# A change to a kernel

A Trainium2 kernel in Tile for eight cores. Each change is traced through the code before it is run; then its result is given, and at the end why.

## The inputs

From the reference program:

~~~python
D_MODEL = 1024
BATCH = 1
SEQ = 512
DEPTH = 1
GRID_W = 64
NA_HEADS = 16
NA_HEAD_DIM = 64
ATTN_W = NA_HEADS * NA_HEAD_DIM
WIN_R = 8
WIN_C = 16
SSD_EXPAND = 2
D_INNER = SSD_EXPAND * D_MODEL
SSD_HEAD_DIM = 64
SSD_HEADS = D_INNER // SSD_HEAD_DIM
SSD_GROUPS = 8
HEADS_PER_GROUP = SSD_HEADS // SSD_GROUPS
D_STATE = 128
CONV_K = 5
CHUNK = 128
CONV_CH = D_INNER + 2 * SSD_GROUPS * D_STATE
NORM_GROUP = D_INNER // SSD_GROUPS
D_FF = 4 * D_MODEL
N_BRANCH = 2
N_IN = 3 * ATTN_W + D_INNER + CONV_CH + 2 * SSD_HEADS + N_BRANCH * D_MODEL
DN_ALPHA = (2 * DEPTH) ** 0.25
DN_BETA = (8 * DEPTH) ** -0.25
LN_EPS = 1e-5
RMS_EPS = 1e-5
kernel_name = "hybrid_natten_ssd_deepnorm_encoder"
~~~

The reference program's inputs, by name, type and shape, before any split over the cores:

~~~text
x: bfloat16 [1, 512, 1024]
ln0_g: bfloat16 [1024]
ln0_b: bfloat16 [1024]
w_in: bfloat16 [1, 1024, 11328]
conv_w: bfloat16 [1, 5, 4096]
conv_b: bfloat16 [1, 4096]
a_log: bfloat16 [1, 2, 32]
dt_bias: bfloat16 [1, 2, 32]
d_skip: bfloat16 [1, 32]
ssd_norm_w: bfloat16 [1, 2048]
rpb: bfloat16 [1, 16, 15, 31]
w_attn_br: bfloat16 [1, 1024, 1024]
w_ssd_br: bfloat16 [1, 2048, 1024]
b_gate: bfloat16 [1, 2048]
w_o: bfloat16 [1, 1024, 1024]
ln1_g: bfloat16 [1, 1024]
ln1_b: bfloat16 [1, 1024]
w_ff1: bfloat16 [1, 1024, 4096]
w_ff2: bfloat16 [1, 4096, 1024]
ln2_g: bfloat16 [1, 1024]
ln2_b: bfloat16 [1, 1024]
~~~

## The kernel

This version passes the check below.

~~~python
import ml_dtypes
import numpy as np
from concourse import bass, mybir
from concourse.libnrt import (
    TRN2_NUM_CORES_PER_NODE as NODE,
    PhysicalAddress,
    get_dma_mask_from_physical,
    logical_to_physical_core_id,
)
BF = mybir.dt.bfloat16
F32 = mybir.dt.float32
AF = mybir.ActivationFunctionType
ALU = mybir.AluOpType
AX = mybir.AxisListType
ET = mybir.EngineType
RG = [list(range(8))]
ALPHA = 2.0 ** 0.25
EPS = 1e-5
ALL = ("core_a", "core_b", "hbm")
def input_shard_spec():
    return {
        "a_log": (None, None, ALL),
        "dt_bias": (None, None, ALL),
        "d_skip": (None, ALL),
        "ssd_norm_w": (None, ALL),
        "rpb": (None, ALL, None, None),
        "w_attn_br": (None, None, "hbm"),
        "w_ssd_br": (None, None, "hbm"),
        "w_o": (None, None, "hbm"),
        "w_ff1": (None, None, "hbm"),
        "w_ff2": (None, None, "hbm"),
    }
def _constants():
    p = np.arange(128)[:, None]
    f = np.arange(128)[None, :]
    parts = [p == f, p <= f, p >= f, p > f, p < f, p == 127 - f]
    out = [m.astype(np.float32) for m in parts]
    cq = 15 - np.arange(128)[:, None] % 16
    for base, w in ((0, 0), (16, 8), (48, 32)):
        c = base + cq
        start = np.clip(c - 8, 0, 48)
        cc = w + np.arange(32)[None, :]
        ok = (cc >= start) & (cc < start + 16)
        out.append(np.where(ok, 0.0, -1e30).astype(np.float32))
    return np.concatenate(out, axis=1).astype(ml_dtypes.bfloat16)
def _mask(arm, base, src, dst):
    ps = logical_to_physical_core_id((base + src) % NODE, arm.node_id_4, trn_type="TRN2")
    pd = logical_to_physical_core_id((base + dst) % NODE, arm.node_id_4, trn_type="TRN2")
    return get_dma_mask_from_physical(ps, pd), PhysicalAddress.from_phys(pd)
def kernel(tc, ins, outs):
    nc = tc.nc
    pid = nc.partition_id()
    x = ins["x"][0]
    out = outs[0][0]
    wv = ins["w_in"][0].rearrange("(k p) n -> p k n", p=128)
    V, S, G, T = nc.vector, nc.scalar, nc.gpsimd, nc.tensor
    with (
        tc.sbuf_pool(name="w", bufs=1) as wp,
        tc.sbuf_pool(name="a", bufs=1) as ap,
        tc.sbuf_pool(name="r", bufs=2) as rp,
        tc.psum_pool(name="ps", bufs=8) as pp,
        tc.tile_pool(name="dr", bufs=1, space=bass.MemoryType.DRAM) as dp,
    ):
        def ps(shape, dt=F32):
            return pp.tile(shape, dt, tag="ps", name="ps")
        def k1(shape, dt=BF):
            return ap.tile(shape, dt, tag="k1", name="k1", bufs=13)
        def k2(shape, dt=BF):
            return ap.tile(shape, dt, tag="k2", name="k2", bufs=12)
        def k4(shape, dt=BF):
            return ap.tile(shape, dt, tag="k4", name="k4", bufs=4)
        cst = ap.tile([128, 864], BF, name="cst")
        ident, U1, L1, GT, LT, flip = (cst[:, i * 128:(i + 1) * 128] for i in range(6))
        amask = cst[:, 768:864].rearrange("p (v c) -> p v c", v=3)
        xt = [k2([128, 1024]) for a in range(4)]
        vecA = ap.tile([16, 128], BF, name="vecA")
        vecC = ap.tile([6, 512], BF, name="vecC")
        vecB = ap.tile([18, 128], BF, name="vecB")
        cw, cb_ = ins["conv_w"][0], ins["conv_b"]
        def kp(a):
            return a.rearrange("(k p) -> k p", p=128)
        loads = tc.manual_schedule(engines={ET.SP, ET.Pool})
        loads.__enter__()
        for a in (0, 2, 1, 3):
            nc.sync.dma_start(out=xt[a][:], in_=x[a * 128:(a + 1) * 128, :])
        nc.sync.dma_start(out=cst[:], in_=nc.inline_tensor(_constants(), name="cst_tab")[:, :])
        nc.sync.dma_start(out=vecA[0:8, :], in_=kp(ins["ln0_g"]))
        nc.sync.dma_start(out=vecA[8:16, :], in_=kp(ins["ln0_b"]))
        w_ea = wp.tile([128, 8, 512], BF, tag="wea", name="w_ea")
        w_eb = wp.tile([128, 8, 676], BF, tag="web", name="w_eb")
        def wload(buf, lo, off, size, mul):
            t = buf[:, :, lo:lo + size]
            nc.sync.dma_start(out=t, in_=wv[:, :, bass.ds(pid * mul + off, size)])
            return t
        w_dt = wload(w_eb, 0, 9216, 36, 4)
        w_xs = wload(w_ea, 0, 5120, 256, 256)
        w_B = wload(w_ea, 256, 7168, 128, 128)
        for v_, r0, n in ((cw, 0, 5), (cb_, 5, 1)):
            nc.sync.dma_start(out=vecC[r0:r0 + n, 0:256], in_=v_[:, bass.ds(pid * 256, 256)])
            nc.sync.dma_start(
                out=vecC[r0:r0 + n, 256:512].rearrange("k (j q) -> k j q", j=2),
                in_=v_[:, 2048:4096].rearrange("k (j q) -> k j q", j=2)[:, :, bass.ds(pid * 128, 128)])
        abc = ap.tile([128, 2, 4], BF, name="abc")
        dbc = ap.tile([128, 2, 4], BF, name="dbc")
        skb = ap.tile([128, 4], BF, name="skb")
        nc.sync.dma_start(out=dbc[:], in_=ins["dt_bias"][0].partition_broadcast(128))
        nc.sync.dma_start(out=abc[:], in_=ins["a_log"][0].partition_broadcast(128))
        w_C = wload(w_ea, 384, 8192, 128, 128)
        w_v = wload(w_eb, 36, 2048, 128, 128)
        rs = dp.tile([2, 512], BF, name="rpbs")
        rflat = ins["rpb"][0].rearrange("h a b -> h (a b)")
        nc.sync.dma_start(out=rs[:, 16:481], in_=rflat)
        nc.sync.dma_start(out=rs[:, 0:16], in_=rflat[:, 0:16])
        nc.sync.dma_start(out=rs[:, 481:512], in_=rflat[:, 0:31])
        nc.sync.dma_start(out=skb[:], in_=ins["d_skip"][0].partition_broadcast(128))
        w_k = wload(w_eb, 164, 1024, 128, 128)
        w_q = wload(w_eb, 292, 0, 128, 128)
        toep = [ap.tile([128, 272], BF, name=f"toep{h}") for h in range(2)]
        w_z = wload(w_eb, 420, 3072, 256, 256)
        def own_half(v):
            return v[bass.ds((pid % 2) * 512, 512)].rearrange("(k p) -> k p", p=128)
        nc.sync.dma_start(out=vecB[0:4, :], in_=own_half(ins["ln1_g"][0]))
        nc.sync.dma_start(out=vecB[4:8, :], in_=own_half(ins["ln1_b"][0]))
        nc.sync.dma_start(out=vecB[8:10, :], in_=kp(ins["ssd_norm_w"][0]))
        for j in range(2):
            nc.sync.dma_start(out=vecB[10 + 4 * j:14 + 4 * j, :], in_=ins["b_gate"][0, bass.ds((pid % 2) * 512 + 1024 * j, 512)].rearrange("(k p) -> k p", p=128))
        w_g = wp.tile([128, 8, 2, 512], BF, tag="wg", name="w_g")
        for j in range(2):
            nc.sync.dma_start(out=w_g[:, :, j, :], in_=wv[:, :, bass.ds((pid % 2) * 512 + 9280 + 1024 * j, 512)])
        hTo = k2([128, 8, 128])
        w_ab = wp.tile([128, 8, 512], BF, name="w_ab")
        nc.sync.dma_start(out=w_ab[:], in_=ins["w_attn_br"][0].rearrange("(k p) n -> p k n", p=128))
        w_sb = wp.tile([128, 16, 512], BF, name="w_sb", tag="wsb")
        nc.sync.dma_start(out=w_sb[:], in_=ins["w_ssd_br"][0].rearrange("(k p) n -> p k n", p=128))
        def half_rows(w, n, pair, o=0, m=None):
            base = n - (pid % 2) * n if pair else (pid % 2) * n
            return w[bass.ds(base + o, m or n), :].rearrange("(k p) n -> p k n", p=128)
        w_o = wp.tile([128, 8, 512], BF, name="w_o")
        w_1 = [wp.tile([128, 8 if i < 2 else 4, 512], BF, name=f"w_1{i}") for i in range(4)]
        for q in range(2):
            nc.sync.dma_start(out=w_o[:, 4 * q:4 * q + 4, :], in_=half_rows(ins["w_o"][0], 512, q))
        def w1_half(i, q):
            return half_rows(ins["w_ff1"][0][:, i * 512:(i + 1) * 512], 512, q)
        def w2_rows(q, o):
            return half_rows(ins["w_ff2"][0], 2048, q, o * 512, 512)
        for q in range(2):
            for i in range(4 - 2 * q):
                nc.sync.dma_start(out=w_1[i][:, 4 * q:4 * q + 4, :], in_=w1_half(i, q))
        g2 = ap.tile([128, 512], BF, name="g2")
        b2 = ap.tile([128, 512], BF, name="b2")
        loads.__exit__(None, None, None)
        sched = tc.manual_schedule(engines={ET.PE, ET.Activation, ET.DVE, ET.Pool})
        sched.__enter__()
        ones = ap.tile([128, 128], BF, name="ones")
        wrm = ap.tile([128, 512], BF, name="wrm")
        V.memset(wrm[:], 0.0)
        V.memset(ones[:], 1.0)
        raws = [k1([128, 516]) for j in range(4)]
        for j in range(4):
            V.memset(raws[j][:, 0:2], 0.0)
            V.memset(raws[j][:, 514:516], 0.0)
        mhalf = ap.tile([128, 4], F32, name="mhalf")
        V.memset(mhalf[:], -0.5)
        qz = [k1([128, 4, 8, 16]) for h in range(2)]
        for h in range(2):
            V.memset(qz[h][64 * (1 - h):64 * (1 - h) + 64], 0.0)
        vecT = ap.tile([128, 16], F32, name="vecT")
        g0, b0 = vecT[:, 0:8], vecT[:, 8:16]
        vecU = ap.tile([128, 18], F32, name="vecU")
        g1, b1, nw = vecU[:, 0:4], vecU[:, 4:8], vecU[:, 8:10]
        half = ap.tile([128, 4, 6], F32, name="half")
        hbg = ap.tile([128, 8], F32, name="hbg")
        cvb = ap.tile([128, 4], F32, name="cvb")
        def small(n, name):
            return rp.tile([128, n], F32, name=name, bufs=4)
        def stats_dve(src):
            st = small(12, "st")
            for j in range(2):
                V.bn_stats(out=st[:, 6 * j:6 * j + 6], in_=src[:, j * 512:(j + 1) * 512])
            mv = small(2, "mv")
            V.bn_aggr(out=mv[:], in_=st[:])
            return mv[:, 0:1], mv[:, 1:2]
        def stats_act(src, junk):
            m, v = small(1, "sm"), small(1, "svr")
            S.activation(junk, src, AF.Identity, scale=1.0 / 1024, accum_out=m[:])
            nm = small(1, "nm")
            S.activation(nm[:], m[:], AF.Copy, scale=-1.0 / 32)
            S.activation(junk, src, AF.Square, scale=1.0 / 32, bias=nm[:], accum_out=v[:])
            return m[:], v[:]
        def rsqrt(var):
            ve = small(1, "ve")
            V.tensor_scalar(out=ve[:], in0=var, scalar1=EPS, scalar2=None, op0=ALU.add)
            rs_ = small(1, "rstd")
            G.tensor_tensor(out=rs_[:], in0=ve[:], in1=mhalf[:, 0:1], op=ALU.pow)
            return rs_[:]
        hT = ap.tile([128, 8, 512], BF, tag="k8", name="hT")
        xn = [k2([128, 1024]) for _ in range(4)]
        pst = [[ps([128, 4, 256], BF) for _ in range(2)] for hf in range(2)]
        def norm(a, m, r):
            V.tensor_scalar(out=xn[a][:], in0=xt[a][:], scalar1=m, scalar2=r, op0=ALU.subtract, op1=ALU.mult)
        def xpose(a):
            for k in range(8):
                T.transpose(pst[a // 2][k // 4][:, k % 4, (a % 2) * 128:(a % 2) * 128 + 128], xn[a][:, k * 128:(k + 1) * 128], ident)
        KO = (0, 4, 1, 5, 2, 6, 7, 3)
        def evac(hf, ks=(0, 4, 1, 5, 2, 6, 7, 3)):
            for k in ks:
                o, i = hT[:, k, hf * 256:(hf + 1) * 256], pst[hf][k // 4][:, k % 4, :]
                if k >= 3:
                    V.tensor_scalar(out=o, in0=i, scalar1=g0[:, k:k + 1], scalar2=b0[:, k:k + 1], op0=ALU.mult, op1=ALU.add)
                else:
                    S.activation(o, i, AF.Identity, bias=b0[:, k:k + 1], scale=g0[:, k:k + 1])
        def warm(n):
            pw = ps([128, 512])
            for _ in range(n):
                T.matmul(pw[:], lhsT=ident, rhs=cst[:, 0:512], start=True, stop=True)
        def warm0(n):
            for _ in range(n):
                T.matmul(pw[:], lhsT=wrm[:, 0:128], rhs=wrm[:], start=True, stop=True)
        m0_, v0_ = stats_dve(xt[0][:])
        r0_ = rsqrt(v0_)
        m2_, v2_ = stats_act(xt[2][:], xn[2][:])
        m3_, v3_ = stats_act(xt[3][:], xn[3][:])
        m1_, v1_ = stats_dve(xt[1][:])
        r1_ = rsqrt(v1_)
        norm(0, m0_, r0_)
        r2_ = rsqrt(v2_)
        pw = ps([128, 512])
        warm0(15)
        pvA = ps([128, 16], BF)
        T.transpose(pvA[:], vecA[:], ident[0:16, 0:16])
        V.tensor_copy(vecT[:], pvA[:])
        norm(1, m1_, r1_)
        norm(2, m2_, r2_)
        xpose(0)
        warm0(1)
        xpose(1)
        xpose(2)
        warm0(3)
        evac(0, (0, 4, 1, 5))
        r3_ = rsqrt(v3_)
        evac(0, (2, 6, 7))
        norm(3, m3_, r3_)
        evac(0, (3,))
        pdt = ps([128, 4, 36])
        def dtproj(c):
            for k in KO:
                T.matmul(pdt[:, c, :], lhsT=hT[:, k, c * 128:(c + 1) * 128], rhs=w_dt[:, k, :], start=(k == KO[0]), stop=(k == KO[-1]))
        def cproj(pr, j, lo, hi):
            for k in KO:
                lhs = w_xs[:, k, j * 128:(j + 1) * 128] if j < 2 else (w_B, w_C)[j - 2][:, k, :]
                T.matmul(pr[:, lo:hi], lhsT=lhs, rhs=hT[:, k, lo:hi], start=(k == KO[0]), stop=(k == KO[-1]))
        pr = [ps([128, 512]) for j in range(2)]
        xpose(3)
        evac(1)
        dtproj(0)
        dtproj(1)
        pvC = ps([128, 4, 6], BF)
        for j in range(4):
            T.transpose(pvC[:, j, :], vecC[:, j * 128:(j + 1) * 128], ident[0:6, 0:6])
        V.tensor_scalar(out=half[:], in0=pvC[:], scalar1=0.5, scalar2=None, op0=ALU.mult)
        V.tensor_scalar(out=cvb[:], in0=pvC[:, :, 5], scalar1=0.5, scalar2=None, op0=ALU.mult)
        cproj(pr[0], 0, 0, 256)
        cproj(pr[1], 1, 0, 256)
        for c in (2, 3):
            dtproj(c)
        cproj(pr[0], 0, 256, 512)
        cproj(pr[1], 1, 256, 512)
        draw = ap.tile([128, 4, 2, 4], F32, name="draw")
        for d in range(2):
            V.tensor_tensor(out=draw[:, :, d, :], in0=pdt[:, :, 32 * d:32 * d + 4], in1=dbc[:, d:d + 1, :].to_broadcast([128, 4, 4]), op=ALU.add)
        dab = ap.tile([128, 32], F32, name="dab")
        drf = draw[:].rearrange("p a b c -> p (a b c)")
        V.scalar_tensor_tensor(out=dab[:], in0=drf, scalar=-1.0, in1=drf, op0=ALU.mult, op1=ALU.max)
        def rawcopy(j, p_, f):
            f(raws[j][:, 2:514], p_[:])
        rawcopy(0, pr[0], V.tensor_copy)
        rawcopy(1, pr[1], V.tensor_copy)
        dex = ap.tile([128, 32], F32, name="dex")
        S.activation(dex[:], dab[:], AF.Exp, scale=-1.0)
        dln = ap.tile([128, 32], F32, name="dln")
        S.activation(dln[:], dex[:], AF.Ln, bias=1.0)
        aex = ap.tile([128, 8], F32, name="aex")
        S.activation(aex[:], abc[:].rearrange("p a b -> p (a b)"), AF.Exp)
        dg = {j: k2([128, 5, 128]) for j in (0, 2, 3)}
        def diag(j):
            for k in range(5):
                V.tensor_scalar(out=dg[j][:, k, :], in0=ident, scalar1=half[:, j, k:k + 1], scalar2=None, op0=ALU.mult)
        def pconv(j):
            acc, *ps_ = (k2([128, 512], F32) for _ in range(5))
            S.activation(acc[:], raws[j][:, 0:512], AF.Identity, scale=half[:, j, 0:1], bias=cvb[:, j:j + 1])
            for k in range(1, 5):
                S.activation(ps_[k - 1][:], raws[j][:, k:k + 512], AF.Copy, scale=half[:, j, k:k + 1])
                G.tensor_tensor(out=acc[:], in0=acc[:], in1=ps_[k - 1][:], op=ALU.add)
            return acc
        def ptanh(acc):
            th = rp.tile([128, 512], BF, name="th")
            S.activation(th[:], acc[:], AF.Tanh)
            return th, acc
        diag(0)
        for h in range(2):
            src = rs[h:h + 1, 0:1]
            nc.gpsimd.dma_start(
                out=toep[h][:, 0:265],
                in_=bass.AP(tensor=src.tensor, offset=src.offset, ap=[[31, 8], [1, 16], [1, 265]]))
        nc.gpsimd.dma_start(out=hTo[:], in_=hT[:, :, bass.ds((pid // 2) * 128, 128)])
        hTa = k1([128, 4, 128])
        nc.gpsimd.dma_start(out=hTa[:], in_=hT[:, bass.ds((pid % 2) * 4, 4), bass.ds((pid // 2) * 128, 128)])
        dt = ap.tile([128, 4, 8], F32, name="dt")
        V.scalar_tensor_tensor(out=dt[:].rearrange("p a b -> p (a b)"), in0=drf, scalar=0.0, in1=dln[:], op0=ALU.max, op1=ALU.add)
        adt = ap.tile([128, 4, 8], F32, name="adt")
        V.scalar_tensor_tensor(out=adt[:], in0=dt[:], scalar=-1.0, in1=aex[:].unsqueeze(1).to_broadcast([128, 4, 8]), op0=ALU.mult, op1=ALU.mult)
        adtb = ap.tile([128, 4, 8], BF, name="adtb")
        V.tensor_copy(out=adtb[:], in_=adt[:])
        sched.__exit__(None, None, None)
        sched = tc.manual_schedule(engines={ET.PE, ET.Activation, ET.Pool, ET.SP})
        sched.__enter__()
        acc1 = pconv(1)
        def segs(c):
            rf = rp.tile([128, 4, 128], BF, name="rf")
            rb = rp.tile([128, 4, 128], BF, name="rb")
            for h in range(4):
                V.tensor_scalar(out=rf[:, h, :], in0=U1, scalar1=adt[:, c, h:h + 1], scalar2=None, op0=ALU.mult)
                V.tensor_scalar(out=rb[:, h, :], in0=L1, scalar1=adt[:, c, 4 + h:5 + h], scalar2=None, op0=ALU.mult)
            return rf, rb
        wx = k4([128, 4, 4, 128])
        def segexp(c, rf, rb):
            pg = ps([128, 4, 128])
            T.matmul(pg[:], lhsT=GT, rhs=rf[:], start=True, stop=False)
            T.matmul(pg[:], lhsT=LT, rhs=rb[:], start=False, stop=True)
            S.activation(wx[:, c], pg[:], AF.Exp)
        act = [k1([128, 512]) for j in range(4)]
        pcs = {}
        def conv(j):
            pc = pcs[j] = ps([128, 512])
            for k in range(5):
                T.matmul(pc[:], lhsT=dg[j][:, k, :], rhs=raws[j][:, k:k + 512], start=(k == 0), stop=(k == 4))
            th = rp.tile([128, 512], BF, name="th")
            S.activation(th[:], pc[:], AF.Tanh, bias=cvb[:, j:j + 1])
            pl = rp.tile([128, 512], BF, name="pl")
            S.activation(pl[:], pc[:], AF.Identity, bias=cvb[:, j:j + 1])
            return th, pl
        def silu(j, th):
            V.scalar_tensor_tensor(out=act[j][:], in0=th[0][:], scalar=1.0, in1=th[1][:], op0=ALU.add, op1=ALU.mult)
        def proj(w):
            p_ = ps([128, 512])
            for k in range(8):
                T.matmul(p_[:], lhsT=w[:, k, :], rhs=hT[:, k, :], start=(k == 0), stop=(k == 7))
            return p_
        pB = ps([128, 512])
        cproj(pB, 2, 0, 512)
        rawcopy(2, pB, S.copy)
        r_ = segs(0)
        diag(2)
        th0 = conv(0)
        pC = ps([128, 512])
        cproj(pC, 3, 0, 512)
        rawcopy(3, pC, S.copy)
        diag(3)
        bias = [k2([128, 4, 8, 32]) for h in range(2)]
        for h in range(2):
            for j in range(4):
                m0, v_ = (16, 8, 8, 0)[j], (0, 1, 1, 2)[j]
                src = toep[h][:, m0:m0 + 1]
                win = bass.AP(tensor=src.tensor, offset=src.offset, ap=[list(src.ap[0]), [31, 8], [1, 32]])
                G.tensor_tensor(out=bias[h][:, j], in0=win, in1=amask[:, v_:v_ + 1, :].to_broadcast([128, 8, 32]), op=ALU.add)
        silu(0, th0)
        segexp(0, *r_)
        r_ = segs(1)
        th2 = conv(2)
        pdec = ps([128, 3, 4, 8])
        T.matmul(pdec[:, 0, :, 0:4], lhsT=GT, rhs=adtb[:, :, 0:4], start=True, stop=True)
        T.matmul(pdec[:, 0, :, 4:8], lhsT=LT, rhs=adtb[:, :, 4:8], start=True, stop=True)
        T.matmul(pdec[:, 1, :, 0:4], lhsT=U1, rhs=adtb[:, :, 0:4], start=True, stop=True)
        T.matmul(pdec[:, 1, :, 4:8], lhsT=L1, rhs=adtb[:, :, 4:8], start=True, stop=True)
        T.matmul(pdec[:, 2, :, :], lhsT=ones[:], rhs=adtb[:], start=True, stop=True)
        dec = ap.tile([128, 3, 4, 8], F32, name="dec")
        S.activation(dec[:], pdec[:], AF.Exp)
        segexp(1, *r_)
        th1 = ptanh(acc1)
        th3 = conv(3)
        silu(1, th1)
        silu(2, th2)
        r_ = segs(2)
        sdec = ap.tile([128, 4, 8], F32, name="sdec")
        V.tensor_tensor(out=sdec[:], in0=dec[:, 0], in1=dt[:], op=ALU.mult)
        pv = proj(w_v)
        pxt = ps([128, 4, 256], BF)
        for c in range(4):
            for j in range(2):
                T.transpose(pxt[:, c, j * 128:(j + 1) * 128], act[j][:, c * 128:(c + 1) * 128], ident)
        xtok = k2([128, 4, 4, 64])
        S.copy(xtok[:].rearrange("p a b c -> p (a b c)"), pxt[:].rearrange("p a b -> p (a b)"))
        segexp(2, *r_)
        r_ = segs(3)
        BT, CT = act[2], act[3]
        pbt = ps([128, 4, 128], BF)
        for c in range(4):
            T.transpose(pbt[:, c, :], BT[:, c * 128:(c + 1) * 128], ident)
        btok = k1([128, 4, 128])
        S.copy(btok[:], pbt[:])
        silu(3, th3)
        xd = k4([128, 4, 2, 4, 64])
        xs = k4([128, 4, 2, 4, 64])
        xk = k2([128, 4, 4, 64])
        for d in range(2):
            V.tensor_tensor(out=xs[:, :, d], in0=xtok[:], in1=sdec[:, :, 4 * d:4 * d + 4].unsqueeze(3).to_broadcast([128, 4, 4, 64]), op=ALU.mult)
        G.tensor_tensor(out=xk[:], in0=xtok[:], in1=skb[:].unsqueeze(1).unsqueeze(3).to_broadcast([128, 4, 4, 64]), op=ALU.mult)
        segexp(3, *r_)
        vW = k2([128, 4, 8, 32])
        WS = (0, 8, 24, 32)
        for j in range(4):
            i = pv[:].rearrange("p (r c) -> p r c", r=8)[:, :, WS[j]:WS[j] + 32]
            S.copy(vW[:, j], i)
        pk = proj(w_k)
        pcbm = ps([128, 4, 128])
        for c in range(4):
            T.matmul(pcbm[:, c, :], lhsT=BT[:, c * 128:(c + 1) * 128], rhs=CT[:, c * 128:(c + 1) * 128], start=True, stop=True)
        kT = k1([128, 8, 64])
        S.copy(kT[:].rearrange("p a b -> p (a b)"), pk[:])
        cbU = k1([128, 4, 128])
        cbL = k1([128, 4, 128])
        cbf = k1([128, 4, 128])
        S.copy(cbf[:], pcbm[:])
        V.tensor_tensor(out=cbU[:], in0=cbf[:], in1=U1.unsqueeze(1).to_broadcast([128, 4, 128]), op=ALU.mult)
        V.tensor_tensor(out=cbL[:], in0=cbf[:], in1=L1.unsqueeze(1).to_broadcast([128, 4, 128]), op=ALU.mult)
        hst = [k1([128, 2, 4, 64]) for _ in range(3)]
        def state(i):
            for d, c in ((0, i), (1, 3 - i)):
                pst_ = ps([128, 256])
                if i:
                    hd = rp.tile([128, 4, 64], BF, name=f"hd{d}")
                    V.tensor_tensor(out=hd[:], in0=hst[i - 1][:, d], in1=dec[:, 2, c, 4 * d:4 * d + 4].unsqueeze(2).to_broadcast([128, 4, 64]), op=ALU.mult)
                T.matmul(pst_[:], lhsT=btok[:, c, :], rhs=xs[:, c, d].rearrange("p a b -> p (a b)"), start=True, stop=(i == 0))
                if i:
                    T.matmul(pst_[:], lhsT=ident, rhs=hd[:].rearrange("p a b -> p (a b)"), start=False, stop=True)
                S.copy(hst[i][:, d].rearrange("p a b -> p (a b)"), pst_[:])
        szs = [ap.tile([128, 256], BF, name=f"sz{c}") for c in range(4)]
        def zproj(c):
            pz = ps([128, 256])
            for k in range(8):
                T.matmul(pz[:], lhsT=hT[:, k, c * 128:(c + 1) * 128], rhs=w_z[:, k, :], start=(k == 0), stop=(k == 7))
            tz = rp.tile([128, 256], BF, name="tz")
            S.activation(tz[:], pz[:], AF.Tanh, scale=0.5)
            zs[c] = tz, pz
        zs = {}
        def zmul(c):
            tz, pz = zs[c]
            V.scalar_tensor_tensor(out=szs[c][:], in0=tz[:], scalar=1.0, in1=pz[:], op0=ALU.add, op1=ALU.mult)
        ms, tmps = {}, {}
        def mix(c):
            m1 = rp.tile([128, 4, 128], BF, name="mf")
            m2 = rp.tile([128, 4, 128], BF, name="mb")
            V.tensor_tensor(out=m1[:], in0=wx[:, c], in1=cbU[:, c:c + 1, :].to_broadcast([128, 4, 128]), op=ALU.mult)
            V.tensor_tensor(out=m2[:], in0=wx[:, c], in1=cbL[:, c:c + 1, :].to_broadcast([128, 4, 128]), op=ALU.mult)
            ms[c] = m1, m2
        def dirs(c):
            return [d for d in range(2) if (d == 0 and c > 0) or (d == 1 and c < 3)]
        def yoff(c):
            po = ps([128, 2, 256])
            tmp = tmps[c] = rp.tile([128, 2, 4, 64], BF, name="tmpo")
            ds_ = dirs(c)
            for d in ds_:
                h_ = hst[c - 1] if d == 0 else hst[2 - c]
                T.matmul(po[:, d, :], lhsT=CT[:, c * 128:(c + 1) * 128], rhs=h_[:, d].rearrange("p a b -> p (a b)"), start=True, stop=True)
            d0, d1 = ds_[0], ds_[-1] + 1
            V.tensor_tensor(
                out=tmp[:, d0:d1].rearrange("p a b c -> p (a b) c"),
                in0=po[:, d0:d1, :].rearrange("p a (b c) -> p (a b) c", b=4),
                in1=dec[:, 1, c, 4 * d0:4 * d1].unsqueeze(2).to_broadcast([128, 4 * (d1 - d0), 64]), op=ALU.mult)
        ysrc = k4([128, 8, 2, 128])
        v2s, rrs = {}, {}
        def ychunk(c):
            mfc, mbc = ms[c]
            py = ps([128, 256])
            T.matmul(py[:], lhsT=ident, rhs=xk[:, c].rearrange("p a b -> p (a b)"), start=True, stop=False)
            for h in range(4):
                T.matmul(py[:, h * 64:(h + 1) * 64], lhsT=mfc[:, h, :], rhs=xd[:, c, 0, h, :], start=False, stop=False)
                T.matmul(py[:, h * 64:(h + 1) * 64], lhsT=mbc[:, h, :], rhs=xd[:, c, 1, h, :], start=False, stop=False)
            ds_ = dirs(c)
            for d in ds_:
                T.matmul(py[:], lhsT=ident, rhs=tmps[c][:, d].rearrange("p a b -> p (a b)"), start=False, stop=(d == ds_[-1]))
            v2 = v2s[c] = rp.tile([128, 256], BF, name="v2", bufs=3)
            V.tensor_tensor(out=v2[:], in0=szs[c][:], in1=py[:], op=ALU.mult)
            sq = rp.tile([128, 256], BF, tag="th", name="sq")
            ssq = small(1, "ssq")
            S.activation(sq[:], v2[:], AF.Square, accum_out=ssq[:])
            sv = small(1, "sv")
            V.tensor_scalar(out=sv[:], in0=ssq[:], scalar1=1.0 / 256, scalar2=4 * EPS, op0=ALU.mult, op1=ALU.add)
            rr = rrs[c] = small(1, "rr")
            G.tensor_tensor(out=rr[:], in0=sv[:], in1=mhalf[:, 0:1], op=ALU.pow)
        def yout(c):
            yn = rp.tile([128, 256], BF, name="yn")
            V.tensor_scalar(out=yn[:], in0=v2s[c][:], scalar1=rrs[c][:], scalar2=None, op0=ALU.mult)
            pyt = [ps([128, 128], BF) for _ in range(2)] if c == 3 else [ps([128, 2, 128], BF)]
            for j in range(2):
                T.transpose(pyt[j][:] if c == 3 else pyt[0][:, j, :], yn[:, j * 128:(j + 1) * 128], ident)
            for j in range(2):
                o = ysrc[:, 2 * c:2 * c + 2, j, :]
                i = (pyt[j][:].unsqueeze(1) if c == 3 else pyt[0][:, j:j + 1, :]).to_broadcast([128, 2, 128])
                if c == 2 or (c == 3 and j == 0):
                    S.activation(o, i, AF.Copy, scale=nw[:, j:j + 1])
                else:
                    V.tensor_scalar(out=o, in0=i, scalar1=nw[:, j:j + 1], scalar2=None, op0=ALU.mult)
        nmax = ap.tile([128, 2, 4], F32, name="nmax")
        den = ap.tile([128, 2, 4], F32, name="den")
        rden = ap.tile([128, 2, 4], F32, name="rden")
        Ps, pts = {}, {}
        def scores(h, jj):
            if jj == 0:
                Ps[h] = k2([128, 4, 256])
            P_ = Ps[h]
            psc = ps([128, 2, 256])
            T.matmul(psc[:], lhsT=flip, rhs=bias[h][:, 2 * jj:2 * jj + 2].rearrange("p a b c -> p a (b c)"), start=True, stop=False)
            for u in range(2):
                j = 2 * jj + u
                T.matmul(psc[:, u, :], lhsT=qz[h][:, j].rearrange("p a b -> p (a b)"), rhs=kT[:, :, WS[j]:WS[j] + 32], start=False, stop=(u == 1))
            V.tensor_reduce(out=nmax[:, h, 2 * jj:2 * jj + 2], in_=psc[:], axis=AX.X, op=ALU.max, negate=True)
            for u in range(2):
                j = 2 * jj + u
                S.activation(P_[:, j, :], psc[:, u, :], AF.Exp, bias=nmax[:, h, j:j + 1], accum_out=den[:, h, j:j + 1])
        def softmax(h, e=None):
            P_ = Ps[h]
            V.reciprocal(out=rden[:, h, :], in_=den[:, h, :])
            for j in range(4):
                if e is not None:
                    e.activation(P_[:, j, :], P_[:, j, :], AF.Copy, scale=rden[:, h, j:j + 1])
                else:
                    V.tensor_scalar(out=P_[:, j, :], in0=P_[:, j, :], scalar1=rden[:, h, j:j + 1], scalar2=None, op0=ALU.mult)
        def ptrans(h, e=None):
            ppt = ps([128, 8, 128], BF)
            for j in range(4):
                for u in range(2):
                    T.transpose(ppt[:, 2 * j + u, :], Ps[h][:, j, u * 128:(u + 1) * 128], ident)
            pts[h] = k2([128, 8, 128])
            if e == 0:
                return ppt
            (e.tensor_copy if e is not None else S.copy)(pts[h][:], ppt[:])
        def pvmm(h):
            for j in range(4):
                for u in range(2):
                    T.matmul(ppv[64 * h:64 * h + 64, j, :], lhsT=vt[:, 2 * j + u, 64 * h:64 * h + 64], rhs=pts[h][:, 2 * j + u, :], start=(u == 0), stop=(u == 1))
        def gate(j, us):
            if j not in pgs:
                pgs[j] = ps([128, 4, 128])
            for u in us:
                for k in range(8):
                    T.matmul(pgs[j][:, u, :], lhsT=w_g[:, k, j, u * 128:(u + 1) * 128], rhs=hTo[:, k, :], start=(k == 0), stop=(k == 7))
        def gate_act(j):
            for u in range(4):
                S.activation(sg[:, j, u, :], pgs[j][:, u, :], AF.Tanh, scale=0.5, bias=hbg[:, 4 * j + u:4 * j + u + 1])
        pgs = {}
        for d in range(2):
            G.tensor_tensor(out=xd[:, :, d], in0=xtok[:], in1=dt[:, :, 4 * d:4 * d + 4].unsqueeze(3).to_broadcast([128, 4, 4, 64]), op=ALU.mult)
        pq = proj(w_q)
        for h in range(2):
            S.activation(qz[h][64 * h:64 * h + 64], pq[64 * h:64 * h + 64, :].rearrange("p (r j c) -> p j r c", r=8, j=4), AF.Copy, scale=0.125)
        state(0)
        zproj(1)
        zproj(2)
        state(1)
        scores(0, 0)
        pvt = ps([128, 8, 128], BF)
        for j in range(4):
            for u in range(2):
                T.transpose(pvt[:, 2 * j + u, :], vW[:, j, 4 * u:4 * u + 4, :].rearrange("p a b -> p (a b)"), ident)
        vt = k2([128, 8, 128])
        V.tensor_copy(out=vt[:], in_=pvt[:])
        mix(1)
        zmul(1)
        scores(0, 1)
        state(2)
        yoff(1)
        yoff(2)
        zmul(2)
        mix(2)
        scores(1, 0)
        ychunk(1)
        scores(1, 1)
        ychunk(2)
        pvB = ps([128, 18], BF)
        T.transpose(pvB[:], vecB[:], ident[0:18, 0:18])
        V.tensor_copy(out=vecU[:], in_=pvB[:])
        zproj(0)
        yoff(0)
        mix(0)
        yoff(3)
        zmul(0)
        zproj(3)
        softmax(0, S)
        mix(3)
        sg = k2([128, 2, 4, 128])
        gate(1, (0,))
        ychunk(0)
        zmul(3)
        gate(1, (1,))
        ychunk(3)
        yout(1)
        yout(2)
        V.tensor_scalar(out=hbg[:], in0=vecU[:, 10:18], scalar1=0.5, scalar2=None, op0=ALU.mult)
        gate(1, (2,))
        softmax(1)
        ppt0 = ptrans(0, 0)
        ppv = ps([128, 4, 128])
        gate(1, (3,))
        yout(0)
        yout(3)
        S.copy(pts[0][:], ppt0[:])
        arec = ap.tile([128, 8, 128], BF, name="arec")
        yrec = ap.tile([128, 8, 256], BF, name="yrec")
        with tc.collective(replica_groups=RG, shared_outs=[yrec[:]], sems=1, stream="y") as cc:
            inc = cc.remote_dma_broadcast_einops(yrec[:], ysrc[:].rearrange("p s j c -> p s (j c)"), remote_sem=cc.sems[0], rearrange="R p S f -> S p R f")
            cc.wait_inc(cc.sems[0], inc, acquire=[yrec[:]])
        pw = ps([128, 512])
        T.matmul(pw[:, 0:32], lhsT=ident, rhs=w_ea[:, 0, 0:32], start=True, stop=True)
        w_1t = wp.tile([128, 2, 4, 512], BF, tag="wea", name="w_1t")
        nc.sync.dma_start(out=w_1t[:, 0], in_=w1_half(2, 1))
        ptrans(1, V)
        gate(0, (0,))
        pvmm(0)
        gate(0, (1,))
        pvmm(1)
        gate(0, (2, 3))
        gate_act(1)
        oT = k1([128, 512])
        V.tensor_copy(out=oT[:].rearrange("p (r j c) -> p j r c", r=8, j=4), in_=ppv[:].rearrange("p j (r c) -> p j r c", r=8))
        asrc = k2([128, 4, 2, 128])
        V.tensor_copy(out=asrc[:], in_=oT[:].rearrange("p (t c) -> p t c", t=4).unsqueeze(2).to_broadcast([128, 4, 2, 128]))
        with tc.collective(replica_groups=RG, shared_outs=[arec[:]], sems=1, stream="a") as cc:
            inc = cc.remote_dma_broadcast_einops(arec[:], asrc[:].rearrange("p t d c -> p (t d) c"), remote_sem=cc.sems[0], rearrange="R p S f -> S p R f")
            cc.wait_inc(cc.sems[0], inc, acquire=[arec[:]])
        gate_act(0)
        eps = ap.tile([128, 1], F32, name="eps")
        V.memset(eps[:], EPS)
        S.activation(small(1, "junk")[:], eps[:], AF.Sqrt)
        def rsqrt2(var):
            sd = small(1, "sd")
            S.activation(sd[:], var, AF.Sqrt, bias=eps[:])
            rs_ = small(1, "rstd")
            V.reciprocal(out=rs_[:], in_=sd[:])
            return rs_[:]
        V.tensor_scalar(out=sg[:], in0=sg[:], scalar1=0.5, scalar2=0.5, op0=ALU.mult, op1=ALU.add)
        G.tensor_scalar(out=hTa[:], in0=hTa[:], scalar1=ALPHA, scalar2=None, op0=ALU.mult)
        m1 = k1([128, 4, 128])
        m0 = k1([128, 4, 128])
        mT = [k1([128, 2, 128]) for _ in range(2)]
        mR = [k1([128, 2, 128]) for _ in range(2)]
        for hf in range(2):
            pb = ps([128, 2, 128])
            for u in range(2):
                o = (2 * hf + u) * 128
                for k in range(16):
                    T.matmul(pb[:, u, :], lhsT=w_sb[:, k, o:o + 128], rhs=yrec[:, k // 2, (k % 2) * 128:(k % 2) * 128 + 128], start=(k == 0), stop=(k == 15))
            if hf == 0:
                pw = ps([128, 512])
                T.matmul(pw[:, 0:32], lhsT=ident, rhs=w_eb[:, 0, 0:32], start=True, stop=True)
                w_2a = wp.tile([128, 8, 512], BF, tag="web", name="w_2a")
                nc.sync.dma_start(out=w_2a[:, 0:4, :], in_=w2_rows(0, 0))
                nc.sync.dma_start(out=w_1t[:, 1], in_=w1_half(3, 1))
                nc.sync.dma_start(out=g2[:], in_=ins["ln2_g"][0, bass.ds((pid % 2) * 512, 512)].partition_broadcast(128))
                nc.sync.dma_start(out=b2[:], in_=ins["ln2_b"][0, bass.ds((pid % 2) * 512, 512)].partition_broadcast(128))
            V.tensor_tensor(out=m1[:, 2 * hf:2 * hf + 2], in0=sg[:, 1, 2 * hf:2 * hf + 2], in1=pb[:], op=ALU.mult)
        for hf in range(2):
            pa = ps([128, 2, 128])
            for u in range(2):
                o = (2 * hf + u) * 128
                for k in range(8):
                    T.matmul(pa[:, u, :], lhsT=w_ab[:, k, o:o + 128], rhs=arec[:, k, :], start=(k == 0), stop=(k == 7))
            V.tensor_tensor(out=m0[:, 2 * hf:2 * hf + 2], in0=sg[:, 0, 2 * hf:2 * hf + 2], in1=pa[:], op=ALU.mult)
            V.tensor_tensor(out=mT[hf][:], in0=m0[:, 2 * hf:2 * hf + 2], in1=m1[:, 2 * hf:2 * hf + 2], op=ALU.add)
        def exchange(src, dst, stream):
            k = len(src)
            with tc.collective(replica_groups=RG, shared_outs=[d_[:] for d_ in dst], sems=k, alternate_barrier_sems=True, stream=stream) as cc:
                n = 0
                for arm in tc.SwitchCoreId([mybir.EngineType.Pool], n=4 * NODE):
                    r = arm.logical % 8
                    mask, pa_ = _mask(arm, arm.logical - r, r, r ^ 1)
                    n = bin(mask).count("1")
                    for j in range(k):
                        cc.remote_dma(dst[j][:], src[j][:], remote_sem=cc.sems[j], pid=pa_.pnc, routing_id=pa_.rid, dma_engine_mask=mask)
                for j in range(k):
                    cc.wait_inc(cc.sems[j], n, acquire=[dst[j][:]])
        def pair_norm(p_, stream, warmup):
            st = small(12, "st")
            for j in range(2):
                V.bn_stats(out=st[:, 6 * j:6 * j + 6], in_=p_[j][:])
            mvs = ap.tile([128, 2], F32, name="mvs" + stream)
            mvr = ap.tile([128, 2], F32, name="mvr" + stream)
            V.bn_aggr(out=mvs[:], in_=st[:])
            exchange([mvs], [mvr], stream)
            warmup()
            mvt = small(2, "mvt")
            mvd = small(1, "mvd")
            hd_ = small(1, "mvh")
            mvt2 = small(2, "mvt2")
            V.tensor_scalar(out=mvt[:], in0=mvs[:], scalar1=0.5, scalar2=None, op0=ALU.mult)
            V.scalar_tensor_tensor(out=hd_[:], in0=mvr[:, 0:1], scalar=-0.5, in1=mvt[:, 0:1], op0=ALU.mult, op1=ALU.add)
            V.scalar_tensor_tensor(out=mvt2[:], in0=mvr[:], scalar=0.5, in1=mvt[:], op0=ALU.mult, op1=ALU.add)
            V.scalar_tensor_tensor(out=mvd[:], in0=hd_[:], scalar=hd_[:], in1=mvt2[:, 1:2], op0=ALU.mult, op1=ALU.add)
            r = rsqrt2(mvd[:])
            nmr = small(1, "nmr")
            V.scalar_tensor_tensor(out=nmr[:], in0=mvt2[:, 0:1], scalar=-1.0, in1=r, op0=ALU.mult, op1=ALU.mult)
            return mvt2[:, 0:1], r, nmr[:]
        pmx = [ps([128, 256]) for _ in range(2)]
        exchange(mT, mR, "m")
        for k in range(4):
            T.matmul(pmx[k // 2][:, (k % 2) * 128:(k % 2) * 128 + 128], lhsT=hTa[:, k, :], rhs=ident, start=(k % 2 == 0), stop=False, skip_group_check=True)
        for k in range(4):
            for j in range(2):
                T.matmul(pmx[j][:], lhsT=mT[k // 2][:, k % 2, :], rhs=w_o[:, k, j * 256:(j + 1) * 256], start=False, stop=False, skip_group_check=True)
        for hf, j in ((0, 0), (0, 1), (1, 0), (1, 1)):
            for k in range(2):
                T.matmul(pmx[j][:], lhsT=mR[hf][:, k, :], rhs=w_o[:, 4 + 2 * hf + k, j * 256:(j + 1) * 256], start=False, stop=(hf == 1 and k == 1), skip_group_check=True)
        mean, r, nmr = pair_norm(pmx, "s", lambda: warm(12))
        junk = ap.tile([128, 32], BF, name="junk")
        S.copy(junk[:], w_g[:, 0, 0, 0:32])
        w_2b = wp.tile([128, 16, 512], BF, tag="wg", name="w_2b")
        nc.sync.dma_start(out=w_2b[:, 0:4, :], in_=w2_rows(0, 2))
        xn1 = [k1([128, 256]) for _ in range(2)]
        V.tensor_scalar(out=xn1[0][:], in0=pmx[0][:], scalar1=mean, scalar2=r, op0=ALU.subtract, op1=ALU.mult)
        S.activation(xn1[1][:], pmx[1][:], AF.Identity, bias=nmr, scale=r)
        pt1 = [ps([128, 2, 128], BF) for _ in range(2)]
        h1 = [k1([128, 2, 128]) for _ in range(2)]
        h1r = [k1([128, 2, 128]) for _ in range(2)]
        for k in range(4):
            T.transpose(pt1[k // 2][:, k % 2, :], xn1[k // 2][:, (k % 2) * 128:(k % 2) * 128 + 128], ident)
        for k in (0, 2, 1, 3):
            i, o = pt1[k // 2][:, k % 2, :], h1[k // 2][:, k % 2, :]
            if k < 2:
                V.tensor_scalar(out=o, in0=i, scalar1=g1[:, k:k + 1], scalar2=b1[:, k:k + 1], op0=ALU.mult, op1=ALU.add)
            else:
                S.activation(o, i, AF.Identity, bias=b1[:, k:k + 1], scale=g1[:, k:k + 1])
        exchange(h1, h1r, "h")
        uT = [k1([128, 4, 128]) for _ in range(4)]
        uR = [k1([128, 4, 128]) for _ in range(4)]
        pu = [ps([128, 4, 128]) for _ in range(4)]
        def ff1(i, src, q):
            ks = (0, 2, 1, 3) if i == 0 else range(4)
            for u, k in ([(u, k) for k in ks for u in range(4)] if i == 0 else [(u, k) for u in range(4) for k in ks]):
                T.matmul(pu[i][:, u, :], lhsT=(w_1t[:, i - 2, k, :] if q == 1 and i > 1 else w_1[i][:, 4 * q + k, :])[:, u * 128:(u + 1) * 128], rhs=src[k // 2][:, k % 2, :], start=(q == 0 and u == 0 and k == 0), stop=(q == 1 and k == 3), skip_group_check=True)
        ff1(0, h1, 0)
        pw = ps([128, 512])
        pw = ps([128, 512])
        T.matmul(pw[:, 0:32], lhsT=ident, rhs=w_sb[:, 0, 0:32], start=True, stop=True)
        w_2c = wp.tile([128, 8, 512], BF, tag="wsb", name="w_2c")
        nc.sync.dma_start(out=w_2c[:, 0:4, :], in_=w2_rows(1, 2))
        nc.sync.dma_start(out=w_2a[:, 4:8, :], in_=w2_rows(0, 1))
        nc.sync.dma_start(out=w_2b[:, 4:8, :], in_=w2_rows(0, 3))
        for o in range(2):
            nc.sync.dma_start(out=w_2b[:, 8 + 4 * o:12 + 4 * o, :], in_=w2_rows(1, o))
        nc.sync.dma_start(out=w_2c[:, 4:8, :], in_=w2_rows(1, 3))
        for i in range(1, 4):
            ff1(i, h1, 0)
        for i in range(4):
            ff1(i, h1r, 1)
            ru = rp.tile([128, 4, 128], BF, name="ru")
            S.activation(ru[:], pu[i][:], AF.Relu)
            V.tensor_tensor(out=uT[i][:], in0=ru[:], in1=ru[:], op=ALU.mult)
        exchange(uT, uR, "u")
        hown = k1([128, 4, 128])
        for j in range(2):
            G.tensor_scalar(out=hown[:, 2 * j:2 * j + 2], in0=h1[j][:], scalar1=ALPHA, scalar2=None, op0=ALU.mult)
        gat = [k4([128, 4, 2, 256]) for _ in range(2)]
        for g_ in gat:
            G.memset(g_[:], 0.0)
        pf = [ps([128, 256]) for _ in range(2)]
        def ff2(src, w_, first, last):
            for u, j in ([(u, j) for j in range(2) for u in range(4)] if last else [(u, j) for u in range(4) for j in range(2)]):
                T.matmul(pf[j][:], lhsT=src[:, u, :], rhs=w_[:, u, j * 256:(j + 1) * 256], start=(first and u == 0), stop=(last and u == 3), skip_group_check=True)
        for i in range(4):
            ff2(uT[i], w_2a[:, 4 * i:4 * i + 4] if i < 2 else w_2b[:, 4 * i - 8:4 * i - 4], i == 0, False)
        for k in range(4):
            T.matmul(pf[k // 2][:, (k % 2) * 128:(k % 2) * 128 + 128], lhsT=hown[:, k, :], rhs=ident, start=False, stop=False, skip_group_check=True)
        for i in range(4):
            ff2(uR[i], w_2b[:, 8 + 4 * i:12 + 4 * i] if i < 2 else w_2c[:, 4 * i - 8:4 * i - 4], False, i == 3)
        mean, r, nmr = pair_norm(pf, "t", lambda: None)
        o2 = [k1([128, 256]) for _ in range(2)]
        c0 = k1([128, 256], F32)
        V.scalar_tensor_tensor(out=c0[:], in0=pf[0][:], scalar=mean, in1=g2[:, 0:256], op0=ALU.subtract, op1=ALU.mult)
        x1 = k1([128, 256])
        S.activation(x1[:], pf[1][:], AF.Identity, bias=nmr, scale=r)
        V.scalar_tensor_tensor(out=o2[0][:], in0=c0[:], scalar=r, in1=b2[:, 0:256], op0=ALU.mult, op1=ALU.add)
        V.tensor_tensor(out=x1[:], in0=x1[:], in1=g2[:, 256:512], op=ALU.mult)
        V.tensor_tensor(out=o2[1][:], in0=x1[:], in1=b2[:, 256:512], op=ALU.add)
        with tc.collective(replica_groups=RG, shared_outs=[g_[:] for g_ in gat], sems=2, alternate_barrier_sems=True, stream="g") as cc:
            for arm in tc.SwitchCoreId([mybir.EngineType.Pool], n=4 * NODE):
                r = arm.logical % 8
                base = arm.logical - r
                mask, pa_ = _mask(arm, base, r, 0)
                for j in range(2):
                    cc.remote_dma(gat[j][:, r // 2, r % 2, :], o2[j][:], remote_sem=cc.sems[j], pid=pa_.pnc, routing_id=pa_.rid, dma_engine_mask=mask)
                if r == 0:
                    for j in range(2):
                        cc.wait_inc(cc.sems[j], sum(bin(_mask(arm, base, q, 0)[0]).count("1") for q in range(8)), acquire=[gat[j][:]])
        for j in range(2):
            for c, e in ((0, nc.sync), (1, nc.scalar)):
                e.dma_start(out=out[:, c * 512 + j * 256:c * 512 + j * 256 + 256].rearrange("(t p) d -> p t d", p=128), in_=gat[j][:, :, c, :])
        sched.__exit__(None, None, None)
~~~

## The check

Each version is built for the chip and then run in the instruction-level simulator with its race detector on. The run must end, and the outputs must be finite and agree with the reference within bounds. A version can fail by a data race, a semaphore race, a deadlock, NaN or inf, wrong values, a read of memory that it has not written, or a refusal by the build. The simulator fills memory that was never written with NaN and refuses most reads of bytes that still belong to an earlier tile. Tile gives a tile its slot at its first write; tiles of one tag take their slots in the order in which the code first writes them, while other ready work may be reordered; a deadlock over slots is found when the kernel is built.

## Change 1, to the kernel above

~~~diff
--- before.py
+++ after.py
@@ -468,7 +468,7 @@
                 in0=po[:, d0:d1, :].rearrange("p a (b c) -> p (a b) c", b=4),
                 in1=dec[:, 1, c, 4 * d0:4 * d1].unsqueeze(2).to_broadcast([128, 4 * (d1 - d0), 64]), op=ALU.mult)
         ysrc = k4([128, 8, 2, 128])
-        v2s, rrs = {}, {}
+        v2s, rrs, ssqs, yns, pyts = {}, {}, {}, {}, {}
         def ychunk(c):
             mfc, mbc = ms[c]
             py = ps([128, 256])
@@ -479,24 +479,27 @@
             ds_ = dirs(c)
             for d in ds_:
                 T.matmul(py[:], lhsT=ident, rhs=tmps[c][:, d].rearrange("p a b -> p (a b)"), start=False, stop=(d == ds_[-1]))
-            v2 = v2s[c] = rp.tile([128, 256], BF, name="v2", bufs=3)
+            v2 = v2s[c] = rp.tile([128, 256], BF, name="v2", bufs=4)
             V.tensor_tensor(out=v2[:], in0=szs[c][:], in1=py[:], op=ALU.mult)
             sq = rp.tile([128, 256], BF, tag="th", name="sq")
-            ssq = small(1, "ssq")
+            ssq = ssqs[c] = small(1, "ssq")
             S.activation(sq[:], v2[:], AF.Square, accum_out=ssq[:])
+        def ypow(c):
             sv = small(1, "sv")
-            V.tensor_scalar(out=sv[:], in0=ssq[:], scalar1=1.0 / 256, scalar2=4 * EPS, op0=ALU.mult, op1=ALU.add)
+            V.tensor_scalar(out=sv[:], in0=ssqs[c][:], scalar1=1.0 / 256, scalar2=4 * EPS, op0=ALU.mult, op1=ALU.add)
             rr = rrs[c] = small(1, "rr")
             G.tensor_tensor(out=rr[:], in0=sv[:], in1=mhalf[:, 0:1], op=ALU.pow)
-        def yout(c):
-            yn = rp.tile([128, 256], BF, name="yn")
+        def ynorm(c):
+            yn = yns[c] = rp.tile([128, 256], BF, name="yn")
             V.tensor_scalar(out=yn[:], in0=v2s[c][:], scalar1=rrs[c][:], scalar2=None, op0=ALU.mult)
-            pyt = [ps([128, 128], BF) for _ in range(2)] if c == 3 else [ps([128, 2, 128], BF)]
+        def ytrans(c):
+            pyts[c] = [ps([128, 128], BF) for _ in range(2)] if c == 3 else [ps([128, 2, 128], BF)]
             for j in range(2):
-                T.transpose(pyt[j][:] if c == 3 else pyt[0][:, j, :], yn[:, j * 128:(j + 1) * 128], ident)
+                T.transpose(pyts[c][j][:] if c == 3 else pyts[c][0][:, j, :], yns[c][:, j * 128:(j + 1) * 128], ident)
+        def yevac(c):
             for j in range(2):
                 o = ysrc[:, 2 * c:2 * c + 2, j, :]
-                i = (pyt[j][:].unsqueeze(1) if c == 3 else pyt[0][:, j:j + 1, :]).to_broadcast([128, 2, 128])
+                i = (pyts[c][j][:].unsqueeze(1) if c == 3 else pyts[c][0][:, j:j + 1, :]).to_broadcast([128, 2, 128])
                 if c == 2 or (c == 3 and j == 0):
                     S.activation(o, i, AF.Copy, scale=nw[:, j:j + 1])
                 else:
@@ -520,7 +523,6 @@
                 S.activation(P_[:, j, :], psc[:, u, :], AF.Exp, bias=nmax[:, h, j:j + 1], accum_out=den[:, h, j:j + 1])
         def softmax(h, e=None):
             P_ = Ps[h]
-            V.reciprocal(out=rden[:, h, :], in_=den[:, h, :])
             for j in range(4):
                 if e is not None:
                     e.activation(P_[:, j, :], P_[:, j, :], AF.Copy, scale=rden[:, h, j:j + 1])
@@ -577,16 +579,22 @@
         ychunk(1)
         scores(1, 1)
         ychunk(2)
+        ypow(1)
+        ypow(2)
         pvB = ps([128, 18], BF)
         T.transpose(pvB[:], vecB[:], ident[0:18, 0:18])
         V.tensor_copy(out=vecU[:], in_=pvB[:])
         zproj(0)
         yoff(0)
+        yoff(3)
+        zproj(3)
+        sched.__exit__(None, None, None)
+        sched = tc.manual_schedule(engines={ET.PE, ET.Activation, ET.Pool, ET.SP, ET.DVE})
+        sched.__enter__()
+        V.reciprocal(out=rden[:].rearrange("p a b -> p (a b)"), in_=den[:].rearrange("p a b -> p (a b)"))
+        softmax(0, S)
         mix(0)
-        yoff(3)
         zmul(0)
-        zproj(3)
-        softmax(0, S)
         mix(3)
         sg = k2([128, 2, 4, 128])
         gate(1, (0,))
@@ -594,32 +602,42 @@
         zmul(3)
         gate(1, (1,))
         ychunk(3)
-        yout(1)
-        yout(2)
+        ynorm(1)
+        ynorm(2)
+        gate(1, (2,))
+        ypow(0)
+        ytrans(1)
+        ytrans(2)
+        ypow(3)
+        yevac(1)
+        yevac(2)
+        gate(1, (3,))
         V.tensor_scalar(out=hbg[:], in0=vecU[:, 10:18], scalar1=0.5, scalar2=None, op0=ALU.mult)
-        gate(1, (2,))
-        softmax(1)
         ppt0 = ptrans(0, 0)
-        ppv = ps([128, 4, 128])
-        gate(1, (3,))
-        yout(0)
-        yout(3)
+        ynorm(0)
+        ynorm(3)
+        ytrans(0)
+        ytrans(3)
+        yevac(0)
+        yevac(3)
         S.copy(pts[0][:], ppt0[:])
         arec = ap.tile([128, 8, 128], BF, name="arec")
         yrec = ap.tile([128, 8, 256], BF, name="yrec")
         with tc.collective(replica_groups=RG, shared_outs=[yrec[:]], sems=1, stream="y") as cc:
             inc = cc.remote_dma_broadcast_einops(yrec[:], ysrc[:].rearrange("p s j c -> p s (j c)"), remote_sem=cc.sems[0], rearrange="R p S f -> S p R f")
             cc.wait_inc(cc.sems[0], inc, acquire=[yrec[:]])
+        softmax(1)
+        ppv = ps([128, 4, 128])
+        gate(0, (0, 1))
         pw = ps([128, 512])
         T.matmul(pw[:, 0:32], lhsT=ident, rhs=w_ea[:, 0, 0:32], start=True, stop=True)
         w_1t = wp.tile([128, 2, 4, 512], BF, tag="wea", name="w_1t")
         nc.sync.dma_start(out=w_1t[:, 0], in_=w1_half(2, 1))
+        gate(0, (2,))
         ptrans(1, V)
-        gate(0, (0,))
         pvmm(0)
-        gate(0, (1,))
+        gate(0, (3,))
         pvmm(1)
-        gate(0, (2, 3))
         gate_act(1)
         oT = k1([128, 512])
         V.tensor_copy(out=oT[:].rearrange("p (r j c) -> p j r c", r=8, j=4), in_=ppv[:].rearrange("p j (r c) -> p j r c", r=8))
@@ -628,6 +646,9 @@
         with tc.collective(replica_groups=RG, shared_outs=[arec[:]], sems=1, stream="a") as cc:
             inc = cc.remote_dma_broadcast_einops(arec[:], asrc[:].rearrange("p t d c -> p (t d) c"), remote_sem=cc.sems[0], rearrange="R p S f -> S p R f")
             cc.wait_inc(cc.sems[0], inc, acquire=[arec[:]])
+        sched.__exit__(None, None, None)
+        sched = tc.manual_schedule(engines={ET.PE, ET.Activation, ET.Pool, ET.SP})
+        sched.__enter__()
         gate_act(0)
         eps = ap.tile([128, 1], F32, name="eps")
         V.memset(eps[:], EPS)
~~~

### Trace

1. The diff, hunk by hunk.
 - (a) New dictionaries `ssqs, yns, pyts`.
 - (b) `v2` goes from bufs=3 to 4. `ychunk` loses its `sv`/`rr` tail to `ypow`. `yout` splits into `ynorm` (tag `yn`), `ytrans` (PSUM tag `ps`) and `yevac` (writes `ysrc`).
 - (c) `softmax` loses its per-head reciprocal.
 - (d) `ypow(1)`, `ypow(2)` follow `ychunk(2)`. `yoff(3)` and `zproj(3)` move ahead of `mix(0)`, `zmul(0)`. A new manual schedule adds DVE, and one reciprocal covers both heads.
 - (e) The y stages are interleaved with `gate(1, ...)`. `hbg` moves later.
 - (f) `softmax(1)` and `ppv` move behind the "y" collective. The parts of `gate(0, ...)` are reordered around the `w_ea` probe matmul and `ptrans(1, V)`.
 - (g) After the "a" collective the schedule without DVE returns.

2. Names and first writers. `ssqs[c]` is set in `ychunk(c)`; the calls run ychunk 1, 2, then ypow 1, 2, then ychunk 0, 3, then ypow 0, 3. `rrs[c]` is set in `ypow(c)`, before `ynorm(c)` for all four chunks. `yns[c]` precedes `ytrans(c)`, and `pyts[c]` precedes `yevac(c)`. No key is read before it is set.

3. Reciprocal. Is all of `den` written when `V.reciprocal(out=rden[:].rearrange(...), in_=den[:]...)` stands in the code? The `accum_out=den[:, h, j:j + 1]` writes come from scores (0,0), (0,1), (1,0), (1,1), covering 2 × 4 columns, and all four calls precede it. The operand becomes [128, 8] fp32 in SBUF on both sides, legal for VectorE. `softmax(0, S)` follows it, and `softmax(1)` much later still reads `rden[:, 1, j]`. The values equal the old ones, and the ScalarE-to-VectorE dependency is tracked by tile access.

4. Small rotating tags, code order 1, 2, 0, 3.
 - `v2`: four live until `ynorm`. With three slots `ychunk(3)` would have needed one held until `ynorm(1)`, which now comes later; bufs=4 gives the fourth.
 - `ssq`, `sv`, `rr`: `small` has bufs=4 and each gets four uses.
 - `yn`, two slots: `ynorm(1)`, `ynorm(2)` fill them; `ytrans(1)`, `ytrans(2)` read them; only then do `ynorm(0)`, `ynorm(3)` write.
 - `tz`, two slots: tz1 and tz2 end at `zmul(1)`, `zmul(2)`, both before `zproj(0)`. tz0 and tz3 are then live together, exactly two.
 - `tmpo`, two slots: `yoff(0)` follows `ychunk(1)` and `yoff(3)` follows `ychunk(2)`, the last readers of the previous occupants.
 - `mf`/`mb`: `mix(0)` takes the pair freed by `ychunk(1)`, `mix(3)` the pair freed by `ychunk(2)`.

5. PSUM, eight slots under tag `ps`. Moving `zmul(0)` behind `zproj(3)` keeps pz0, po0, po3 and pz3 live: four. po0 and po3 end in their own `yoff` multiply, leaving pz0, pz3. `gate(1, (0,))` adds pgs1, `ychunk(0)` py0: four. After `ychunk(3)` only pgs1 remains. `ytrans(1)`, `ytrans(2)` bring it to three, then `yevac` drops it to one. `ptrans(0, 0)` adds ppt0; `ytrans(0)` one and `ytrans(3)` two: five. After the evacuations and `S.copy(pts[0][:], ppt0[:])` pgs1 remains. Then pgs0, the probe `pw`, ppt1 and ppv: at most five. Although `ppv = ps(...)` is called before `gate(0, (0, 1))`, its first write is in `pvmm(0)`, which is when it takes a slot. Eight is never reached.

6. Does VectorE in code order close a cycle? Its queue: reciprocal, mix 0, zmul 0, mix 3, v2 of 0, zmul 3, v2 of 3, ynorm 1 and 2, sv of 0, sv of 3, yevac 1, hbg, ynorm 0 and 3, yevac 0, yevac 3 (j=1), softmax 1, the ppt1 copy, the oT and asrc copies.
 - v2 of 0 waits for PE's `ychunk(0)`, behind only `gate(1, (0,))`; that chunk needs mix 0, ahead on VectorE, and tmps[0], from an earlier `yoff`.
 - ynorm 1 waits for Pool's pow, issued in `ypow(1)` well before.
 - yevac 1 waits for `ytrans(1)`, which needs only ynorm 1.
 - ynorm 3 waits for the pow of `ypow(3)`, whose sv is earlier on VectorE and whose Square is earlier on ScalarE.
 - ScalarE: softmax 0, Square 0, Square 3, yevac 2, yevac 3 (j=0), pts0 copy, `gate_act(1)`; each input lies earlier in the code.

 Every edge, slot releases included, points backward in the code, so these ordered queues admit no cycle.

7. The boundary. Earlier VectorE work is freely scheduled, later work ordered. Could `mix(0)` overtake `mix(2)` and take its slot? Same-tag first writes follow code order, and the free operations wait on nothing inside the new region. How the schedule's exit treats leftover free work is not printed; the dependencies alone leave it solvable.

8. Collectives. "y" sends `ysrc` after all four `yevac`s, whose writes cover `ysrc[:, 2c:2c+2, j]` for c=0..3, j=0..1: all eight rows. Pool may then block in `cc.wait_inc`; does anything the send needs sit behind that wait? The last Pool operation it needs is the pow of `ypow(3)`, earlier. `softmax(1)`, `ptrans(1, V)`, the pvmm calls and asrc do not use Pool. Each core sends before it waits. Semaphores and destinations are unchanged, and `yrec`, `arec` have their own slots, so an earlier arrival overwrites nothing.

9. Moved accumulation and weights. `gate(0, (0, 1))`, `(2,)`, `(3,)` still run each u's eight matmuls in one uninterrupted chain within the bank. The Trainium skill's PSUM page says `first_mm` clears written bits over the bank while keeping the data, so finished groups at other columns survive the next start. The `w_ea` probe still precedes `w_1t`'s DMA in the code, and that slot must be released by its tracked readers. `hbg` is written before `gate_act(1)`; `vecU`, which feeds `nw`, is written right after `pvB`. `pts[0]` is copied before `pvmm(0)`, and Ps[1] is scaled before `ptrans(1, V)`.

10. k2 first writes stay in the order pts0, pts1, sg, asrc, since `sg` is still first written in `gate_act(1)`. `ysrc` is the fourth k4 tile for four slots. SBUF grows by 512 bytes per partition; a count of the tiles gives about 194 KiB against the roughly 208 KiB usable on the Trainium skill's SBUF page.

11. Weighing. No fault was found. The riskiest access is the fourth `v2`, held across `ychunk(3)` with VectorE in order; `bufs=4` closes it. The remaining doubt is the builder's handling of a free-to-ordered switch on VectorE. The forecast is a pass.

Verdict before the run: it passes the check (chance of passing: 86 in 100).

### Result

The version passed the check.

## Why change 1 passed

A near version deadlocked:

~~~text
concourse.bass_interp.DeadlockException: Deadlock detected!
Tile v2_943 (needed by I-944, InstTensorTensor from kernel.py::483) is waiting for a slot of tag 'v2' (without tag= or offset=, a tile's tag is its name) of pool 'r' (bufs=3); all of that tag's slots are held by v2_810, v2_834, v2_918.
Tile w_1t_1044 (needed by I-1045, InstDMACopy from kernel.py::635) is waiting for a slot of tag 'wea' of pool 'w' (bufs=1); all of that tag's slots are held by w_ea_132.
If the tiles on a line above must be live at the same time, raise bufs= for their tag or give some of them another tag.
[cut]
~~~

From that version to this one:

~~~diff
--- before.py
+++ after.py
@@ -480,5 +480,5 @@
             for d in ds_:
                 T.matmul(py[:], lhsT=ident, rhs=tmps[c][:, d].rearrange("p a b -> p (a b)"), start=False, stop=(d == ds_[-1]))
-            v2 = v2s[c] = rp.tile([128, 256], BF, name="v2", bufs=3)
+            v2 = v2s[c] = rp.tile([128, 256], BF, name="v2", bufs=4)
             V.tensor_tensor(out=v2[:], in0=szs[c][:], in1=py[:], op=ALU.mult)
             sq = rp.tile([128, 256], BF, tag="th", name="sq")
~~~

Change 1 could most easily have broken in the four-chunk run of `v2`. Its first writes come in the order chunk 1, 2, 0, 3, and each tile lives until the `V.tensor_scalar` in `ynorm(c)`. The new schedule `engines={ET.PE, ET.Activation, ET.Pool, ET.SP, ET.DVE}` puts VectorE in code order. There the multiply of `ychunk(3)` stands ahead of `ynorm(1)`, the first reader that could release a slot, so four tiles must be live at once. `name="v2", bufs=4` gives each its own.

The near version differs only in `bufs=3`. Its message says `v2_943`, needed by I-944, an InstTensorTensor, waits while `v2_810, v2_834, v2_918` hold every slot. By code order these are chunks 1, 2 and 0, with chunk 3 waiting. The release sat behind the waiter on one ordered engine. The stalled `w_1t_1044` is likely a consequence: the `w_ea` probe that must run before it is later PE work.

The kernel before the change had `bufs=3` and also wrote `yout(1)` after `ychunk(3)`. What protected it was that DVE was absent from that manual schedule, so the normalisation of chunk 1 could be scheduled ahead of the fourth multiply. The rule, that an in-order engine cannot free a slot with an instruction behind the one waiting for it, comes from the code and the message.

On a chip. No chip run of this version is shown, and a pass in the simulator leaves that open.

The trace in hindsight. The forecast was right. Steps 4 and 6 decided it: four `v2` tiles held across `ychunk(3)` on an ordered VectorE, closed by `bufs=4`. Two statements are false. Step 4: "held until ynorm(1), which now comes later"; the normalisation of chunk 1 already stood after `ychunk(3)` in `yout(1)`, and what changed is that VectorE became ordered. Step 8: "Pool may then block in `cc.wait_inc`"; by default it executes nothing and holds no engine, and later accesses to `yrec` wait, so its question had no hazard behind it. Step 7 and the closing doubt in step 11 rested on unprinted builder behaviour at the schedule switch; the pass shows that this switch builds and runs in the simulator. Whether the space in step 10 fits is settled too, since the build accepted it; the figure of 194 KiB itself is not shown by the run.

To carry over. When an engine is added to a manual schedule, recount the live tiles of each rotating tag in that engine's code order, since a releasing read that used to be scheduled early may now sit behind the write that needs its slot.
